# A change to a kernel

A Trainium2 kernel in raw Bass. Each change is traced through the code before it is run; then its result is given, and at the end why.

## The inputs

From the reference program:

~~~python
D_MODEL = 1024
BATCH = 1
SEQ = 512
DEPTH = 1
HEAD_DIM = 64
FOX_HEADS = 8
SB_HEADS = 4
POOL_GROUPS = 4
POOL_WINDOWS = (2, 4, 8, 16)
POOL_GROUP_DIM = 64
FOX_W = FOX_HEADS * HEAD_DIM
SB_W = SB_HEADS * HEAD_DIM
POOL_W = POOL_GROUPS * POOL_GROUP_DIM
D_MIX = FOX_W + POOL_W + SB_W
Q_BLOCK = 128
EPS = 1e-6
NEG = -1e30
IN_SPLITS = (
    FOX_W, FOX_W, FOX_W, FOX_W,
    FOX_HEADS,
    POOL_W, POOL_W,
    SB_W, SB_W, SB_W, SB_W,
)
D_IN = sum(IN_SPLITS)
DEPTH_2 = 2
N_A_LAYERS = DEPTH_2 // 2
N_B_LAYERS = DEPTH_2 - N_A_LAYERS
M_HEADS = 4
M_DV = D_MODEL // M_HEADS
M_DK = M_DV // 2
M_CHUNK = 64
GATE_CAP = 15.0
M_QK_W = M_HEADS * M_DK
M_V_W = M_HEADS * M_DV
M_IN_COLS = 2 * M_QK_W + 2 * M_V_W + 2 * M_HEADS
M_SPLITS = [M_QK_W, 2 * M_QK_W, 2 * M_QK_W + M_V_W, 2 * M_QK_W + 2 * M_V_W, 2 * M_QK_W + 2 * M_V_W + M_HEADS]
A_HEAD_DIM = 64
A_Q_HEADS = D_MODEL // A_HEAD_DIM
A_KV_HEADS = 4
A_GROUP = A_Q_HEADS // A_KV_HEADS
WINDOW = 128
PLE_DIM = 256
def setup_inputs(seed=0):
    out = dict(first_inputs(seed))
    for name, value in second_inputs(seed + 1).items():
        if name != "x":
            out[name + "_2"] = value
    return out
def setup_inputs(seed=0):
    import zlib
    import numpy as np
    out = dict(_drawn_inputs(seed))
    spreads = {}
    factors = {'norm_g': 4.388,
     'q_norm_g': 31.036,
     'k_norm_g': 26.308,
     'pool_scale': 22.882,
     'a_b_igate_2': 200.0,
     'a_head_norm_g_2': 200.0,
     'kv_b_2': 8.0,
     'b_b_q_2': 47.857,
     'b_sinks_2': 8.0,
     'b_b_o_2': 4.247,
     'ple_b_gate_2': 8.0,
     'a_b_fgate_2': 8.0}
    for name, (base, spread) in spreads.items():
        noise = np.random.default_rng([zlib.crc32(name.encode()), seed]).standard_normal(out[name].shape)
        drawn = base * np.exp(spread * noise) if base else spread * noise
        out[name] = __import__('jax').numpy.asarray(drawn.astype(out[name].dtype))
    for name, factor in factors.items():
        out[name] = (out[name] * factor).astype(out[name].dtype)
    return out
~~~

## The kernel

This version passes the check below. Parts that the changes do not touch are left out, as marked.

~~~python
from contextlib import ExitStack
import numpy as np
import concourse.bass as bass
from concourse import mybir
F32 = mybir.dt.float32
F32R = mybir.dt.float32r
I32 = mybir.dt.int32
BF16 = mybir.dt.bfloat16
ACT = mybir.ActivationFunctionType
ALU = mybir.AluOpType
P = 128
T = 512
NT = T // P
D = 1024
KD = D // P
D_FF = 4 * D
HALF_FF = D_FF // 2 // P
HD = 64
FOX_HEADS, SB_HEADS, POOL_GROUPS = 8, 4, 4
M_HEADS, M_DK, M_DV = 4, 128, 256
Q_HEADS, KV_HEADS = 16, 4
# ... lines 22 to 30 left out
ACC = 4
# ... lines 32 to 42 left out
        self.first, self.tiles, self.per_tile, self.reader = first, tiles, per_tile, reader
# ... lines 44 to 46 left out
        self.before = act_before if reader == "act" else dve_before
def plan():
    out, block, act, dve = {}, 0, 0, 0
    for name, tiles, per_tile, reader in PHASES:
# ... lines 51 to 56 left out
def constant_columns():
# ... lines 58 to 86 left out
    at, cols = {}, []
    for name, a in parts.items():
        a = np.asarray(a, np.float32)
        at[name] = (sum(x.shape[1] for x in cols), a.shape[1])
        cols.append(a)
    return at, np.ascontiguousarray(np.concatenate(cols, 1))
CONST_AT, CONSTANTS = constant_columns()
# ... lines 94 to 97 left out
PARAM_AT = {}
for _name, _width in PARAM_WIDTHS:
    PARAM_AT[_name] = (sum(w for _, w in PARAM_AT.values()), _width)
N_PARAMS = sum(w for _, w in PARAM_WIDTHS)
Q_ORDER = [(2 * g + half) * 4 + j for g in range(2) for j in range(4) for half in range(2)]
# ... lines 103 to 116 left out
def early(i, n):
    return isinstance(i, int) and i < n
def build(nc, x, weights, constants, params, positions, ple_in, out, stop=None, probe=None):
    with ExitStack() as ctx:
# ... lines 121 to 125 left out
        A_hi = sb("A_hi", [P, KD, T], F32R)
# ... lines 127 to 131 left out
        PARAM = sb("PARAM", [P, N_PARAMS])
        SUM, SQSUM = sb("SUM", [P, T]), sb("SQSUM", [P, T])
        SQ = sb("SQ", [P, 2, T])
        MEAN, RSTD = sb("MEAN", [P, T]), sb("RSTD", [P, T])
        COS, SIN = sb("COS", [P, T]), sb("SIN", [P, T])
        MIX = sb("MIX", [P, 2, T])
        SMALL = sb("SMALL", [P, 64])
        GK = sb("GK", [P, 2])
        EPS_COL = sb("EPS_COL", [P, 2])
        HOLD, HOLD_ACT = sb("HOLD", [1, 1 + W_SLOTS]), sb("HOLD_ACT", [1, 9])
        IDENT_B, FOX_MASK_B = sb("IDENT_B", [P, P], BF16), sb("FOX_MASK_B", [P, P], BF16)
# ... lines 143 to 148 left out
        with ExitStack() as part:
            QK = sb("QK", [P, 8, T], F32, part)
# ... lines 151 to 154 left out
            with ExitStack() as sub:
# ... lines 156 to 159 left out
                STAGE_Q, STAGE_K = sb("STAGE_Q", [P, T], F32, sub), sb("STAGE_K", [P, T], F32, sub)
                PR, PT = sb("PR", [P, 2, T], F32, sub), sb("PT", [P, 2, T], F32, sub)
                O_T = sb("O_T", [P, NT, P], F32, sub)
# ... lines 163 to 165 left out
            with ExitStack() as sub:
                SP_T = sb("SP_T", [P, NT, T], F32, sub)
                SB_TMP = sb("SB_TMP", [P, 2, T], F32, sub)
                ATT = sb("ATT", [P, NT, T], F32, sub)
        with ExitStack() as part:
# ... lines 171 to 180 left out
            with ExitStack() as sub:
                MK = sb("MK", [P, T], F32, sub)
                DEC = sb("DEC", [P, NT, T], F32, sub)
                DIAG = sb("DIAG", [P, NT, P], F32, sub)
        with ExitStack() as part:
            QK3 = sb("QK3", [P, 10, T], F32, part)
            V3 = sb("V3", [P, NT, 2, P], F32, part)
            RAWQ, ROT = sb("RAWQ", [P, 2, T], F32, part), sb("ROT", [P, T], F32, part)
            STAGE_Q3 = sb("STAGE_Q3", [P, T], F32, part)
            PR3, PT3 = sb("PR3", [P, 2, T], F32, part), sb("PT3", [P, 2, T], F32, part)
            O_T3 = sb("O_T3", [P, NT, P], F32, part)
# ... lines 192 to 198 left out
        PS = ctx.enter_context(nc.psum_tensor("PS", [P, 8, T], F32))
        def const(name, width=None, row=slice(None), skip=0):
            at, full = CONST_AT[name]
            return CONST[row, at + skip:at + skip + (width or full)]
        def param(name, i=0, rows=slice(None)):
            at = PARAM_AT[name][0]
# ... lines 205 to 211 left out
        a_hi, a_lo = sem("a_hi"), sem("a_lo")
# ... lines 213 to 217 left out
        act_own, dve_own = sem("act_own"), sem("dve_own")
# ... lines 219 to 221 left out
        mix_ready = sem("mix_ready")
# ... lines 223 to 229 left out
        sb_scored, sb_soft, sb_sp1, sb_sp, sb_summed, sb_att, sb_weighed = (
            sem("sb_" + n) for n in ("scored", "soft", "sp1", "sp", "summed", "att", "weighed"))
# ... lines 232 to 234 left out
        m_staged, m_scored, m_diag, m_dec, m_w, m_weighed, m_h, m_aggr, m_sd, m_normed, m_turned = (
            sem("m_" + n) for n in ("staged", "scored", "diag", "dec", "w", "weighed", "h", "aggr", "sd", "normed", "turned"))
        rope_swapped, roped = sem("rope_swapped"), sem("roped")
        class Attention:
            def __init__(self, name):
                self.staged = sem(name + "_staged")
                self.scored = sem(name + "_scored")
                self.scores_read = sem(name + "_scores_read")
                self.maxed = sem(name + "_maxed")
                self.exped = sem(name + "_exped")
# ... lines 245 to 247 left out
                self.o_read = sem(name + "_o_read")
                self.pair_turned = sem(name + "_pair_turned")
        FOX, SWA = Attention("fox"), Attention("swa")
        def fox_keys(i):
# ... lines 252 to 258 stand in the diff
            return bass.ds(p * 2 + (at + h), 1)
        H2F = MQK[:].rearrange("p a t -> p (a t)").rearrange("p (h i c) -> p h i c", h=M_HEADS, i=NT)
        class Own:
            def __init__(self, eng, s):
# ... lines 263 to 267 left out
            def wait(self):
                n = self.n
                if self.loop is not None:
                    n = self.start + (self.n - self.start) + self.loop * self.per
                self.eng.wait_ge(self.s, n)
            def enter(self, loop, per):
                self.loop, self.start, self.per = loop, self.n, per
            def leave(self, rounds):
                assert self.n - self.start == self.per, (self.n - self.start, self.per)
                self.n = self.start + rounds * self.per
                self.loop = None
        A_STAGE = {n: i for i, n in enumerate(["norm", "mixed1", "x1", "mixed2", "ln0", "ln1", "ple0", "mixed3",
# ... lines 280 to 282 left out
        def _(sp):
            sp.dma_start(X[:], x).then_inc(x_in, 16)
            sp.dma_start(CONST[:], constants).then_inc(c_in, 16)
            sp.dma_start(PARAM[:], params).then_inc(c_in, 16)
# ... lines 287 to 315 left out
        def _(pe):
            def product(phase, hi, lo, ready, ready_at, tiles_k=KD, beside=None):
# ... lines 318 to 322 left out
                def tile(i, j):
                    bank = j % ACC
                    if not early(i, ACC):
                        pe.wait_ge(sums_read[ph.reader], ph.before + i - ACC + 1)
                    for b in range(per):
                        slot = (ph.first + j * per + b) % W_SLOTS
                        pe.wait_ge(w_lo, i * per + (ph.first + b + 1))
                        for k in range(KD):
# ... lines 331 to 334 left out
                            first, last = kk == 0, kk == per * KD - 1
# ... lines 336 to 346 left out
            def turn_values(phase, at):
                ph = PLAN[phase]
                def turn(i):
                    pe.wait_ge(by_act, ph.before + i + 1)
                    if i >= 2:
                        pe.wait_ge(v_ready, at + i - 1)
                    for t in range(NT):
                        mm = pe.transpose(PS[:, beside_bank(i), t * P:t * P + P], SQ[:, i % 2, t * P:t * P + P],
                                          const("ident"))
                    mm.then_inc(turned, 1)
                return turn
            def angles():
                pe.wait_ge(c_in, 32)
                pe.wait_ge(pos_float, 1)
                pe.matmul(PS[:, 6, :], const("one", row=slice(0, 1)), POS_F[:], start=True, stop=True).then_inc(pos_wide, 1)
            def first_norm():
                pe.wait_ge(sq_added, KD)
                pe.matmul(PS[:, 5, :], const("mean"), SQSUM[:], start=True, stop=True).then_inc(stats_done, 1)
            def head_norm(i):
# ... lines 366 to 368 left out
                pe.matmul(PS[:, beside_bank(i), :], const("head_mean"), SQ[:, i % 2, :], start=True,
                          stop=True).then_inc(qk_ms, 1)
            def spread_rows(rows, n, ready, ready_at, spread, used, banks):
                pe.wait_ge(ready, ready_at)
                for h in range(n):
                    if h >= len(banks):
                        pe.wait_ge(used, h - len(banks) + 1)
                    pe.matmul(PS[:, banks[h % len(banks)], :], const("select", P, slice(0, rows.shape[0]), h * P), rows,
# ... lines 377 to 391 stand in the diff
                        if log_gates is not None:
                            pe.matmul(PS[:, bank, 0:width], ONE_B[:], log_gates(p, h)[:, 0:width], start=False, stop=False)
                        mw = mask.shape[1] if width >= mask.shape[1] else width
                        mm = pe.matmul(PS[:, bank, width - mw:width], IDENT_B[:], mask[:, mask.shape[1] - mw:], start=False,
                                       stop=True)
                        mm.then_inc(S.scored, 1)
                    def transposes(n):
                        first, width = keys(n % NT)
                        pe.wait_ge(S.exped, u(n) + 1)
                        if not early(u(n), 2):
                            pe.wait_ge(S.turned_read, u(n) - 1)
                        for j in range(width // P):
                            mm = pe.transpose(PS[:, 6 + n % 2, j * P:j * P + P], PR_[:, n % 2, j * P:j * P + P],
                                              const("ident"))
                        mm.then_inc(S.turned, 1)
                    def weigh(n):
                        h, i = n // NT, n % NT
                        first, width = keys(i)
                        pe.wait_ge(S.turned_read, u(n) + 1)
                        if not early(u(n), 2):
                            pe.wait_ge(S.o_read, u(n) - 1)
                        for j in range(width // P):
                            mm = pe.matmul(PS[:, n % 2, 0:HD], PT_[:, n % 2, j * P:j * P + P],
                                           values(p, first // P + j, h), start=j == 0, stop=(j + 1) * P == width)
# ... lines 416 to 432 stand in the diff
                    pe.wait_ge(pooled, c + 1)
                    at = PARAM_AT["w_pool"][0] + c * P
                    pe.matmul(PS[:, 3, :], PARAM[:, at:at + P], POOLED[:], start=True, stop=True).then_inc(pool_done, 1)
            def stick_breaking():
                for h in range(SB_HEADS):
                    c, half = h // 2, slice(h % 2 * HD, h % 2 * HD + HD)
# ... lines 439 to 444 left out
                    for j in range(NT):
                        width = T - j * P
                        pe.matmul(PS[:, j, 0:width], const("minus_later"), SP_T[:, j, 0:width], start=False,
                                  stop=True, skip_group_check=True)
                        for i in range(j + 1, NT):
                            pe.matmul(PS[:, j, (i - j) * P:width], const("minus_one"), SP_T[:, i, 0:T - i * P],
                                      start=False, stop=True, skip_group_check=True)
                        pe.matmul(PS[:, j, 0:P], const("ident"), const("before_add"), start=False, stop=True,
                                  skip_group_check=True).then_inc(sb_summed, 1)
                    for j in range(NT):
                        pe.wait_ge(sb_att, NT * h + j + 1)
                        mm = pe.matmul(PS[half, 4 + c, j * P:T], V1[:, j, 4 + c, half], ATT[:, j, 0:T - j * P],
                                       start=j == 0, stop=j == NT - 1, skip_group_check=True)
                    mm.then_inc(sb_weighed, 1)
            def matrix_memory():
                pe.wait_ge(m_rows, 1)
                for t in range(NT):
                    for r in range(2):
                        mm = pe.transpose(PS[:, 6, (t * 2 + r) * M_HEADS:(t * 2 + r + 1) * M_HEADS],
                                          ROWS[:, r * 3, t * P:t * P + P], const("ident", M_HEADS, slice(0, M_HEADS)))
                mm.then_inc(m_cols_turned, 1)
                spread_rows(ROWS[:, 2, :], M_HEADS, m_rows, 1, m_spread, m_spread_read, (4, 5))
                def head(h, round_, first=False):
# ... lines 468 to 473 left out
                    for i in range(NT):
# ... lines 475 to 477 left out
                        for j in range(i + 1):
                            mm = pe.matmul(PS[:, 4 + i, 0:M_DV + 1], DEC[:, j, (i - j) * P:(i - j + 1) * P],
# ... lines 480 to 486 left out
                for f in range(KD):
                    if f >= 2:
                        pe.wait_ge(mix_ready, 2 * KD + f - 1)
                    for t in range(NT):
                        h, c = f // 2, f % 2
                        mm = pe.transpose(PS[:, 4 + f % 2, t * P:t * P + P],
# ... lines 493 to 506 left out
            def embed(l):
# ... lines 508 to 511 left out
                for i in range(KD):
# ... lines 513 to 517 left out
                    for k in range(2):
                        w = slice((quarter * 2 + k) * P, (quarter * 2 + k + 1) * P)
# ... lines 520 to 522 left out
                        mm = pe.matmul(PS[:, i % ACC, :], W_hi[:, slot, w], P_lo[:, k, :], start=False, stop=k == 1)
                    if quarter == 3:
                        mm.then_inc(block_done, 1)
                    else:
                        mm.then_inc(proj_part, 1)
            def rope_swap(i):
# ... lines 529 to 532 left out
                pe.matmul(PS[:, beside_bank(i), :], const("rope"), RAWQ[:, i % 2, :], start=True,
# ... lines 534 to 539 left out
            from_a("v1", "norm", turn_values("v1", 0))
            from_a("silu1", "norm")
            pair = softmax_attention(FOX, fox_keys, (PR, PT, O_T, STAGE_Q, STAGE_K),
                                     lambda p, j, h: V1[:, j, p, h * HD:h * HD + HD], FOX_MASK_B,
                                     lambda p, h: NEG_C[:, p * 2 + h, :])
# ... lines 545 to 553 stand in the diff
            from_a("out1", "mixed1")
            from_a("gates2", "x1")
            from_a("qk2", "x1")
            from_a("v2", "x1", turn_values("v2", 6))
            from_a("o2", "x1")
# ... lines 559 to 564 left out
            embed(0)
            from_a("rope3", "ple0", rope_swap)
            pe.wait_ge(roped, 10)
            from_a("v3", "ple0", turn_values("v3", 14))
            pe.wait_ge(v_ready, 16)
# ... lines 570 to 578 stand in the diff
            embed(1)
        @block.scalar
        def _(act):
            own = Own(act, act_own)
            held = [0]
            def sums(phase, step):
                ph = PLAN[phase]
                def tile(i, j):
                    act.wait_ge(block_done, (i + 1) * int(ph.per_tile) + ph.first)
                    step(i, PS[:, j % ACC, :], ph.before + i)
                grouped(act, ph.tiles, tile, ACC)
            def split(source, k, stage, ready, at):
                act.wait_ge(ready, at)
                act.activation(A_hi[:, k, :], source, ACT.Copy).then_inc(a_hi, 1)
            def hold():
                at = held[0] = held[0] % 8 + 1
                act.activation(HOLD_ACT[:, at:at + 1], HOLD_ACT[:, 0:1], ACT.Copy)
            def log_one_plus_exp(dst, src):
                own(act.activation(dst, src, ACT.Abs))
                own.wait()
                own(act.activation(dst, dst, ACT.Exp, scale=-1.0))
                own.wait()
                return act.activation(dst, dst, ACT.Ln, bias=1.0)
# ... lines 602 to 620 left out
            def head_sd(i):
# ... lines 622 to 624 left out
                act.activation(MIX[:, i % 2, :], PS[:, 4 + i % 2, :], ACT.Sqrt, bias=EPS_COL[:, 0:1]).then_inc(qk_sd, 1)
            def fox_qk(i, bank, at):
                act.activation(QK[:, i, :], bank, ACT.Copy).then_inc(by_act, 1)
                act.wait_ge(by_act, at + 1)
                if i >= 2:
                    act.wait_ge(qk_ms, i - 1)
                act.activation(SQ[:, i % 2, :], QK[:, i, :], ACT.Square).then_inc(qk_sq, 1)
                if i:
                    head_sd(i - 1)
            def read_spread(dst, n, spread, used, banks):
                for h in range(n):
                    act.wait_ge(spread, h + 1)
                    act.activation(dst[:, h, :], PS[:, banks[h % len(banks)], :], ACT.Copy).then_inc(used, 1)
            def sb_pool(i, bank, at):
                if i < 2:
                    act.activation(SBQK[:, i, :], bank, ACT.Copy, scale=QK_SCALE).then_inc(by_act, 1)
                elif i < 4:
                    act.activation(SBQK[:, i, :], bank, ACT.Copy).then_inc(by_act, 1)
                else:
                    act.activation(PX[:, i - 4, PAD:], bank, ACT.Copy).then_inc(by_act, 1)
            def values(at_v, bias=False):
                def step(i, bank, at):
                    if i >= 2:
                        act.wait_ge(turned, at_v + i - 1)
                    if bias:
                        act.activation(SQ[:, i % 2, :], bank, ACT.Identity, bias=param("b_v", i)).then_inc(by_act, 1)
                    else:
                        act.activation(SQ[:, i % 2, :], bank, ACT.Copy).then_inc(by_act, 1)
                return step
            def into(dst, func, bias=None):
                def step(i, bank, at):
# ... lines 656 to 664 stand in the diff
                        _, width = keys(n % NT)
                        act.wait_ge(S.turned, u(n) + 1)
# ... lines 667 to 693 stand in the diff
                    for j in range(NT):
                        width = T - j * P
                        act.wait_ge(sb_scored, NT * h + j + 1)
                        if NT * h + j >= 2:
                            act.wait_ge(sb_sp1, NT * h + j - 1)
                        tmp = SB_TMP[:, j % 2, 0:width]
                        log_one_plus_exp(tmp, PS[:, j, 0:width]).then_inc(sb_soft, 1)
                    for j in range(NT):
                        width = T - j * P
# ... lines 703 to 705 left out
                        act.activation(ATT[:, j, 0:width], PS[:, j, 0:width], ACT.Exp).then_inc(sb_att, 1)
                    if h % 2:
                        c = h // 2
                        split(MIX[:, c, :], 6 + c, 1, mix_ready, 8 + 6 + c + 1)
            def memory_gates(i, bank, at):
                act.activation(MG[:, 0, :], bank[0:36], ACT.Identity, bias=param("b_gates", 0, slice(0, 36))).then_inc(by_act, 1)
                act.wait_ge(by_act, at + 1)
                act.activation(MG[:, 1, :], MG[:, 0, :], ACT.Tanh, scale=1.0 / CAP).then_inc(m_tanh, 1)
                act.wait_ge(m_capped, 1)
                fg = slice(32, 32 + M_HEADS)
                log_one_plus_exp(MG[fg, 0, :], MG[fg, 2, :]).then_inc(m_soft, 1)
                act.wait_ge(m_log_f, 1)
                act.activation(ROWS[:, 3, :], MG[fg, 1, :], ACT.Copy).then_inc(m_shifted, 1)
            def matrix_memory():
# ... lines 720 to 722 left out
                act.activation(MCOL[:, :, 1, :], cols[:, :, 1, :], ACT.Exp, scale=-1.0).then_inc(m_cols, 1)
                act.wait_ge(m_cols, 1)
                read_spread(NEG_M, M_HEADS, m_spread, m_spread_read, (4, 5))
                def head(h, first=False):
# ... lines 727 to 732 left out
                    for j in range(NT):
# ... lines 734 to 737 left out
                        if j + 1 < NT:
                            act.activation(DEC[:, j, P:T - j * P], NEG_M[:, h, (j + 1) * P:T], ACT.Exp,
                                           bias=u).then_inc(m_dec, 1)
# ... lines 741 to 744 left out
                act.activation(SMALL[:, 16:32].rearrange("p (h i) -> p h i", h=M_HEADS), AGGR[:, :, :, 1], ACT.Sqrt,
                               bias=EPS_COL[:, 1:2]).then_inc(m_sd, 1)
# ... lines 747 to 762 left out
            def mlp(l):
                for half, letter in enumerate("ab"):
                    base = HALF_FF * (2 * l + half)
                    def hidden(i, bank, at):
# ... lines 767 to 772 left out
                        act.activation(H_hi[:, i, :], SQR[:, slot, :], ACT.Copy).then_inc(h_hi, 1)
                    ph = PLAN[f"up{l}{letter}"]
                    at_j = [0]
                    def tile(i, j):
                        at_j[0] = j
                        act.wait_ge(block_done, i + (ph.first + 1))
# ... lines 779 to 781 left out
            def embed(l):
# ... lines 783 to 786 left out
                act.activation(P_hi[:], SQ[:], ACT.Copy).then_inc(p_hi, 1)
# ... lines 788 to 794 left out
            def rope(i, bank, at):
                if i >= 2:
                    act.wait_ge(roped, i - 1)
                act.activation(RAWQ[:, i % 2, :], bank, ACT.Identity, bias=param("b_rope", i)).then_inc(by_act, 1)
# ... lines 799 to 802 left out
            head_sd(7)
            act.wait_ge(fox_rows, 3)
            for part in range(3):
                act.dma_start(NEG_C[part:part + 1, :, :], FF_PART[:, part, :]).then_inc(fox_gates_in, 16)
# ... lines 807 to 818 stand in the diff
            act.wait_ge(block_done, PLAN["out1"].last)
            for k in range(KD):
                split(X[:, k, :], k, 2, by_dve, PLAN["out1"].before + k + 1)
            sums("gates2", memory_gates)
            sums("qk2", into(lambda i: MQK[:, 2 * i if i < M_HEADS else 2 * (i - M_HEADS) + 1, :], ACT.Copy))
# ... lines 824 to 826 left out
            squares("out2", 0)
            layer_norm(0, "mix_g0", "mix_b0", "ln0")
            mlp(0)
            embed(0)
# ... lines 831 to 842 stand in the diff
            embed(1)
            act.wait_ge(out_done, 16 * KD)
        @block.vector
        def _(dve):
            own = Own(dve, dve_own)
            def low_part(k, stage_at, source):
                dve.wait_ge(a_hi, k + (stage_at + 1))
                dve.tensor_tensor(A_lo[:, k, :], source, A_hi[:, k, :].bitcast(F32), ALU.subtract).then_inc(a_lo, 1)
# ... lines 851 to 858 left out
            def angles():
# ... lines 860 to 867 left out
                own(dve.tensor_scalar(ANG[:], PS[:, 6, :], const("inv_freq"), None, ALU.mult))
                own.wait()
                own(dve.tensor_scalar(TURN[:], ANG[:], 1.0 / two_pi, magic, ALU.mult, ALU.add))
                own.wait()
                own(dve.tensor_scalar(TURN[:], TURN[:], magic, None, ALU.subtract))
                own.wait()
                for c in (c1, c2, c3):
                    own(dve.scalar_tensor_tensor(out=ANG[:], in0=TURN[:], scalar=-c, in1=ANG[:], op0=ALU.mult, op1=ALU.add))
                    own.wait()
# ... lines 877 to 893 left out
            def first_norm():
# ... lines 895 to 899 left out
                for k in range(KD):
                    mix_slot(k, 0)
                    dve.scalar_tensor_tensor(out=MIX[:, k % 2, :], in0=X[:, k, :], scalar=param("norm_g", k), in1=RSTD[:],
                                             op0=ALU.mult, op1=ALU.mult).then_inc(mix_ready, 1)
# ... lines 904 to 909 left out
            def fox_gates():
# ... lines 911 to 913 left out
                own.wait()
                own(running_sum(FF[:, 1, :], FF[:, 2, :]))
                own.wait()
                own(dve.tensor_scalar(FF[:, 0, :], FF[:, 1, :], -1.0, None, ALU.mult))
                own.wait()
                for part in range(3):
                    dve.tensor_copy(FF_PART[:, part, :], FF[:, 0, :]).then_inc(fox_rows, 1)
                    if part < 2:
                        dve.wait_ge(fox_rows, part + 1)
                        own(dve.tensor_tensor(FF[:, 0, :], FF[:, 0, :], FF_PART[:, part, :], ALU.subtract))
                        own.wait()
            def fox_qk():
                for i in range(8):
                    dve.wait_ge(qk_sd, i + 1)
                    own(dve.reciprocal(MIX[:, i % 2, :], MIX[:, i % 2, :]))
                    own.wait()
                    g = GK[:, 0:1] if i < 4 else param("k_norm_g")
                    dve.scalar_tensor_tensor(out=QK[:, i, :], in0=QK[:, i, :], scalar=g, in1=MIX[:, i % 2, :],
                                             op0=ALU.mult, op1=ALU.mult).then_inc(qk_normed, 1)
            def store_values(at_v, n, dst):
                for i in range(n):
# ... lines 935 to 941 stand in the diff
                        h, i = n // NT, n % NT
                        dve.wait_ge(S.weighed, u(n) + 1)
                        total = SMALL[:, 4 + n % 4:5 + n % 4]
                        if sinks:
                            own(dve.tensor_tensor(total, total, SMALL[:, 8 + n % 4:9 + n % 4], ALU.add))
                            own.wait()
                        own(dve.reciprocal(SMALL[:, 14 + n % 2:15 + n % 2], total))
                        own.wait()
                        dve.tensor_scalar(O_[:, i, h * HD:h * HD + HD], PS[:, n % 2, 0:HD], SMALL[:, 14 + n % 2:15 + n % 2],
                                          None, ALU.mult).then_inc(S.o_read, 1)
# ... lines 952 to 958 stand in the diff
                            dve.tensor_scalar(SMALL[:, n % 4:n % 4 + 1], SMALL[:, 12 + n % 2:13 + n % 2],
                                              sinks(p, n // NT), -1.0, ALU.max, ALU.mult).then_inc(S.maxed, 1)
# ... lines 961 to 977 stand in the diff
                for c in range(2):
                    src, dst = PX[:, c, :], 0
                    steps = POOL_WINDOWS[2 * c + 1].bit_length() - 1
                    for s in range(steps):
                        rows = slice(HD, P) if s == steps - 1 else slice(0, P)
                        own.wait()
# ... lines 984 to 986 left out
                    own.wait()
# ... lines 988 to 990 left out
                    own(dve.tensor_scalar(POOLED[0:HD, :], WIN[0:HD, narrow, PAD:], const("inv_window", 1, slice(0, HD), c),
                                          None, ALU.mult))
                    own(dve.tensor_scalar(POOLED[HD:P, :], WIN[HD:P, wide, PAD:], const("inv_window", 1, slice(HD, P), c),
                                          None, ALU.mult))
                    own.wait()
                    own(dve.tensor_tensor(POOLED[:, 0:PAD], POOLED[:, 0:PAD], const("count_fix", PAD, skip=c * PAD), ALU.mult))
                    own.wait()
# ... lines 998 to 1000 left out
                    dve.scalar_tensor_tensor(out=MIX[:, c, :], in0=PS[:, 3, :], scalar=param("pool_scale", c),
                                             in1=G1[:, 4 + c, :], op0=ALU.mult, op1=ALU.mult).then_inc(mix_ready, 1)
                    low_part(4 + c, 8, MIX[:, c, :])
            def stick_breaking():
                for h in range(SB_HEADS):
                    for j in range(NT):
                        width = T - j * P
                        dve.wait_ge(sb_soft, NT * h + j + 1)
                        dve.scalar_tensor_tensor(out=SP_T[:, j, 0:width], in0=PS[:, j, 0:width], scalar=0.0,
                                                 in1=SB_TMP[:, j % 2, 0:width], op0=ALU.max, op1=ALU.add).then_inc(sb_sp1, 1)
# ... lines 1011 to 1113 left out
            def matrix_memory():
# ... lines 1115 to 1160 left out
                for f in range(KD):
                    dve.wait_ge(m_turned, f + 1)
                    mix_slot(f, 24)
                    dve.scalar_tensor_tensor(out=MIX[:, f % 2, :], in0=PS[:, 4 + f % 2, :], scalar=param("head_g", f),
                                             in1=O2[:, f, :], op0=ALU.mult, op1=ALU.mult).then_inc(mix_ready, 1)
                    if f:
                        low_part(f - 1, 24, MIX[:, (f - 1) % 2, :])
                low_part(KD - 1, 24, MIX[:, (KD - 1) % 2, :])
            def rope():
                ph = PLAN["rope3"]
                for i in range(10):
                    s = 1.0 if i < 2 else QK_SCALE
                    dve.wait_ge(rope_swapped, i + 1)
                    own(dve.scalar_tensor_tensor(out=QK3[:, i, :], in0=RAWQ[:, i % 2, :], scalar=s, in1=COS[:],
# ... lines 1175 to 1179 left out
                    own.wait()
                    dve.tensor_tensor(QK3[:, i, :], QK3[:, i, :], ROT[:], ALU.add).then_inc(roped, 1)
            prepare()
            dve.wait_ge(c_in, 32)
            dve.tensor_copy(IDENT_B[:], const("ident"))
            dve.tensor_copy(FOX_MASK_B[:], const("fox_mask"))
            dve.tensor_copy(BAND_MASK_B[:], const("band_mask"))
            dve.tensor_copy(ONE_B[:], const("one", P, slice(0, 3)))
            own(dve.tensor_scalar(GK[:, 0:1], param("q_norm_g"), QK_SCALE, None, ALU.mult))
            angles()
            first_norm()
            fox_gates()
            fox_qk()
# ... lines 1193 to 1203 stand in the diff
            for k in range(KD):
                low_part(k, KD * A_STAGE["x1"], X[:, k, :])
            memory_gates()
            store_values(6, 8, lambda i: V2[:, :, i // 2, i % 2 * P:i % 2 * P + P])
            matrix_memory()
            residual("out2", 0, ALPHA)
            layer_norm(0, KD * A_STAGE["ln0"])
            mlp(0)
            layer_norm(1, KD * A_STAGE["ln1"])
            embed(0)
# ... lines 1214 to 1227 stand in the diff
            layer_norm(3, KD * A_STAGE["ln3"])
            embed(1)
def _blocks(w):
    k, m = w.shape
# ... lines 1232 to 1237 left out
def lay_out(a):
# ... lines 1239 to 1262 left out
    def col(v, at=0):
# ... lines 1264 to 1272 left out
    sinks = np.broadcast_to(a["b_sinks_2"][0][np.array(Q_ORDER)][None, :], (P, Q_HEADS))
# ... lines 1274 to 1309 left out
~~~

## The check

Each version is built for the chip and then run in the instruction-level simulator with its race detector on. The run must end, and the outputs must be finite and agree with the reference within bounds. A version can fail by a data race, a semaphore race, a deadlock, NaN or inf, wrong values, a read of memory that it has not written, or a refusal by the build. The simulator fills memory that was never written with NaN and refuses most reads of bytes that still belong to an earlier tile.

## Change 1, to the kernel above

~~~diff
--- before.py
+++ after.py
@@ -252,7 +252,10 @@
             return 0, (i + 1) * P
         def swa_keys(i):
             return (0, P) if i == 0 else ((i - 1) * P, 2 * P)
-        def sink_at(p, h, g):
+        def sinks_at(p):
+            at = PARAM_AT["sinks"][0]
+            return slice(at + 2 * p, at + 2 * p + 2) if isinstance(p, int) else bass.ds(p * 2 + at, 2)
+        def sink_at(p, h):
             at = PARAM_AT["sinks"][0]
             if isinstance(p, int):
                 return slice(at + 2 * p + h, at + 2 * p + h + 1)
@@ -377,15 +380,20 @@
                               start=True, stop=True).then_inc(spread, 1)
             def softmax_attention(S, keys, stage, values, mask, log_gates=None):
                 PR_, PT_, O_, Q_, K_ = stage
-                def pair(p, k_tile, stages):
+                def turn_outputs(p):
+                    pe.wait_ge(S.o_read, p * 8 + 8)
+                    for t in range(NT):
+                        mm = pe.transpose(PS[:, 2, t * P:t * P + P], O_[:, t, :], const("ident"))
+                    mm.then_inc(S.pair_turned, 1)
+                def pair(p, k_tile, stages, first=False):
                     def u(n):
                         return p * 8 + n
                     def scores(n):
                         h, i = n // NT, n % NT
                         first, width = keys(i)
-                        bank = 4 + n % 2
-                        if not early(u(n), 2):
-                            pe.wait_ge(S.exped, u(n) - 1)
+                        bank = 3 + n % 3
+                        if n >= 3:
+                            pe.wait_ge(S.exped, u(n) - 2)
                         half = slice(h * HD, h * HD + HD)
                         pe.matmul(PS[:, bank, 0:width], Q_[half, i * P:i * P + P], k_tile[half, first:first + width],
                                   start=True, stop=False)
@@ -416,17 +424,17 @@
                         mm.then_inc(S.weighed, 1)
                     pe.wait_ge(S.staged, stages)
                     scores(0)
+                    scores(1)
                     for n in range(8):
-                        if n + 1 < 8:
-                            scores(n + 1)
+                        if n + 2 < 8:
+                            scores(n + 2)
                         transposes(n)
                         if n:
                             weigh(n - 1)
+                        if n == 1 and not first:
+                            turn_outputs(p - 1)
                     weigh(7)
-                    pe.wait_ge(S.o_read, u(8))
-                    for t in range(NT):
-                        mm = pe.transpose(PS[:, 2, t * P:t * P + P], O_[:, t, :], const("ident"))
-                    mm.then_inc(S.pair_turned, 1)
+                pair.turn_outputs = turn_outputs
                 return pair
             def pool_product():
                 for c in range(2):
@@ -545,9 +553,10 @@
             pe.wait_ge(fox_gates_in, 48)
             pe.wait_ge(v_ready, 6)
             pe.wait_ge(by_act, PLAN["silu1"].act_before + 8)
-            pair(0, STAGE_K, 2)
+            pair(0, STAGE_K, 2, first=True)
             with pe.Fori(1, 4) as p:
                 pair(p, STAGE_K, p * 2 + 2)
+            pair.turn_outputs(3)
             pool_product()
             pe.wait_ge(a_lo, KD * 1 + 6)
             stick_breaking()
@@ -570,9 +579,10 @@
             for g in range(2):
                 pair = softmax_attention(SWA, swa_keys, (PR3, PT3, O_T3, STAGE_Q3, None),
                                          lambda p, j, h: V3[:, j, g, h * HD:h * HD + HD], BAND_MASK_B)
-                pair(4 * g, QK3[:, g, :], 4 * g + 1)
+                pair(4 * g, QK3[:, g, :], 4 * g + 1, first=g == 0)
                 with pe.Fori(4 * g + 1, 4 * g + 4) as p:
                     pair(p, QK3[:, g, :], p + 1)
+            pair.turn_outputs(7)
             from_a("out3", "mixed3")
             layer_stats(2)
             mlp(1)
@@ -656,9 +666,20 @@
                     b = {} if bias is None else {"bias": param(bias, i)}
                     act.activation(dst(i), bank, func, **b).then_inc(by_act, 1)
                 return step
-            def softmax_attention(S, keys, stage, tiles, mixed_at, a_at, sinks):
+            def softmax_attention(S, keys, stage, mixed_at, sinks=None):
                 PR_, PT_, Q_, K_ = stage
-                def pair(p, stage_key=None, first=False):
+                def place(p, query, key=None, first=False):
+                    if not first:
+                        act.wait_ge(S.scored, p * 8)
+                        hold()
+                    act.activation(Q_[:], query, ACT.Copy).then_inc(S.staged, 1)
+                    if key is not None:
+                        act.activation(K_[:], key, ACT.Copy).then_inc(S.staged, 1)
+                def mixed(p):
+                    act.wait_ge(mix_ready, p + (mixed_at + 1))
+                    hold()
+                    act.activation(A_hi[:, p, :], MIX[:, 0, :], ACT.Copy).then_inc(a_hi, 1)
+                def pair(p, place_next=None, first=False):
                     def u(n):
                         return p * 8 + n
                     def copy(n):
@@ -667,27 +688,29 @@
                         if not early(u(n), 2):
                             act.wait_ge(S.weighed, u(n) - 1)
                         act.activation(PT_[:, n % 2, 0:width], PS[:, 6 + n % 2, 0:width], ACT.Copy).then_inc(S.turned_read, 1)
-                    if not first:
-                        act.wait_ge(S.scored, u(0))
-                        hold()
-                    act.activation(Q_[:], tiles(p), ACT.Copy).then_inc(S.staged, 1)
-                    if stage_key is not None:
-                        act.activation(K_[:], stage_key, ACT.Copy).then_inc(S.staged, 1)
+                    if sinks:
+                        if not first:
+                            act.wait_ge(S.o_read, u(0) - 2)
+                            hold()
+                        own(act.activation(SMALL[:, 40:42], sinks(p), ACT.Copy))
+                        own.wait()
                     for n in range(8):
                         _, width = keys(n % NT)
                         act.wait_ge(S.maxed, u(n) + 1)
                         neg_max = SMALL[:, n % 4:n % 4 + 1]
                         if sinks:
-                            hold()
-                            act.activation(SMALL[:, 8 + n % 4:9 + n % 4], sinks(p, n // NT), ACT.Exp, bias=neg_max)
-                        act.activation(PR_[:, n % 2, 0:width], PS[:, 4 + n % 2, 0:width], ACT.Exp, bias=neg_max,
+                            act.activation(SMALL[:, 8 + n % 4:9 + n % 4], SMALL[:, 40 + n // NT:41 + n // NT], ACT.Exp,
+                                           bias=neg_max)
+                        act.activation(PR_[:, n % 2, 0:width], PS[:, 3 + n % 3, 0:width], ACT.Exp, bias=neg_max,
                                        accum_out=SMALL[:, 4 + n % 4:5 + n % 4]).then_inc(S.exped, 1)
                         if n:
                             copy(n - 1)
+                        if n == 3 and not first:
+                            mixed(p - 1)
+                        if n == 6 and place_next:
+                            place_next(p + 1)
                     copy(7)
-                    act.wait_ge(mix_ready, p + (mixed_at + 1))
-                    hold()
-                    act.activation(A_hi[:, p, :], MIX[:, 0, :], ACT.Copy).then_inc(a_hi, 1)
+                pair.place, pair.mixed = place, mixed
                 return pair
             def stick_breaking():
                 for h in range(SB_HEADS):
@@ -807,12 +830,16 @@
             sums("sbpool1", sb_pool)
             sums("v1", values(0))
             sums("silu1", into(lambda i: G1[:, i, :], ACT.Silu))
-            pair = softmax_attention(FOX, fox_keys, (PR, PT, STAGE_Q, STAGE_K), lambda p: QK[:, p, :], 8, 8, None)
+            pair = softmax_attention(FOX, fox_keys, (PR, PT, STAGE_Q, STAGE_K), 8)
             act.wait_ge(qk_normed, 8)
             act.wait_ge(fox_gates_in, 48)
-            pair(0, QK[:, 4, :], True)
-            with act.Fori(1, 4) as p:
-                pair(p, QK[:, p + 4, :])
+            place = lambda p: pair.place(p, QK[:, p, :], QK[:, p + 4, :])
+            pair.place(0, QK[:, 0, :], QK[:, 4, :], first=True)
+            pair(0, place, first=True)
+            with act.Fori(1, 3) as p:
+                pair(p, place)
+            pair(3)
+            pair.mixed(3)
             for c in range(2):
                 split(MIX[:, c, :], 4 + c, 1, mix_ready, 8 + 4 + c + 1)
             stick_breaking()
@@ -831,12 +858,16 @@
             sums("rope3", rope)
             sums("v3", values(14, True))
             act.wait_ge(roped, 10)
-            for g in range(2):
-                pair = softmax_attention(SWA, swa_keys, (PR3, PT3, STAGE_Q3, None), lambda p: QK3[:, p + 2, :], 24, 24,
-                                         lambda p, h: PARAM[:, sink_at(p, h, g)])
-                pair(4 * g, None, g == 0)
-                with act.Fori(4 * g + 1, 4 * g + 4) as p:
-                    pair(p)
+            pair = softmax_attention(SWA, swa_keys, (PR3, PT3, STAGE_Q3, None), 24, lambda p: PARAM[:, sinks_at(p)])
+            place = lambda p: pair.place(p, QK3[:, p + 2, :])
+            pair.place(0, QK3[:, 2, :], first=True)
+            pair(0, place, first=True)
+            with act.Fori(1, 7) as p:
+                own.enter(p - 1, 1)
+                pair(p, place)
+                own.leave(6)
+            pair(7)
+            pair.mixed(7)
             squares("out3", 2)
             layer_norm(2, "mix_g1", "mix_b1", "ln2")
             mlp(1)
@@ -935,7 +966,7 @@
                     dve.wait_ge(turned, at_v + i + 1)
                     dve.tensor_copy(dst(i), PS[:, 4 + i % 2, :].rearrange("p (t f) -> p t f", t=NT)).then_inc(v_ready, 1)
             def softmax_attention(S, keys, O_, a_at, sinks, gate):
-                def pair(p):
+                def pair(p, first_pair=False):
                     def u(n):
                         return p * 8 + n
                     def finish(n):
@@ -952,7 +983,7 @@
                     for n in range(8):
                         first, width = keys(n % NT)
                         dve.wait_ge(S.scored, u(n) + 1)
-                        dve.tensor_reduce(SMALL[:, 12 + n % 2:13 + n % 2], PS[:, 4 + n % 2, 0:width],
+                        dve.tensor_reduce(SMALL[:, 12 + n % 2:13 + n % 2], PS[:, 3 + n % 3, 0:width],
                                           mybir.AxisListType.X, ALU.max).then_inc(S.scores_read, 1)
                         dve.wait_ge(S.scores_read, u(n) + 1)
                         if sinks:
@@ -961,17 +992,25 @@
                         else:
                             dve.tensor_scalar(SMALL[:, n % 4:n % 4 + 1], SMALL[:, 12 + n % 2:13 + n % 2],
                                               -1.0, None, ALU.mult).then_inc(S.maxed, 1)
-                        if n >= 2:
-                            finish(n - 2)
-                    finish(6)
-                    finish(7)
+                        if n == 2 and not first_pair:
+                            mix(p - 1)
+                        if n == 4 and not first_pair:
+                            low_part(p - 1, a_at, MIX[:, 0, :])
+                        if n >= 3:
+                            finish(n - 3)
+                    for n in (5, 6, 7):
+                        finish(n)
+                def mix(p):
                     dve.wait_ge(a_lo, p + a_at)
                     dve.wait_ge(S.pair_turned, p + 1)
                     if gate:
                         dve.tensor_tensor(MIX[:, 0, :], PS[:, 2, :], gate(p), ALU.mult).then_inc(mix_ready, 1)
                     else:
                         dve.tensor_copy(MIX[:, 0, :], PS[:, 2, :]).then_inc(mix_ready, 1)
+                def mixed(p):
+                    mix(p)
                     low_part(p, a_at, MIX[:, 0, :])
+                pair.mixed = mixed
                 return pair
             def pool():
                 own(dve.memset(WIN[:, :, 0:PAD], 0.0))
@@ -1193,11 +1232,12 @@
             store_values(0, 6, lambda i: V1[:, :, i, :])
             pair = softmax_attention(FOX, fox_keys, O_T, 8, None, lambda p: G1[:, p, :])
             dve.wait_ge(by_act, PLAN["silu1"].act_before + 8)
-            pair(0)
+            pair(0, True)
             with dve.Fori(1, 4) as p:
                 own.enter(p - 1, 8)
                 pair(p)
                 own.leave(3)
+            pair.mixed(3)
             pool()
             stick_breaking()
             residual("out1")
@@ -1214,14 +1254,14 @@
             dve.wait_ge(angle_done, 1)
             rope()
             store_values(14, 2, lambda i: V3[:, :, i, :])
-            for g in range(2):
-                pair = softmax_attention(SWA, swa_keys, O_T3, KD * A_STAGE["mixed3"],
-                                         lambda p, h: PARAM[:, sink_at(p, h, g)], None)
-                pair(4 * g)
-                with dve.Fori(4 * g + 1, 4 * g + 4) as p:
-                    own.enter(p - (4 * g + 1), 16)
-                    pair(p)
-                    own.leave(3)
+            pair = softmax_attention(SWA, swa_keys, O_T3, KD * A_STAGE["mixed3"], lambda p, h: PARAM[:, sink_at(p, h)],
+                                     None)
+            pair(0, True)
+            with dve.Fori(1, 8) as p:
+                own.enter(p - 1, 16)
+                pair(p)
+                own.leave(7)
+            pair.mixed(7)
             residual("out3", 2, ALPHA, "b_o")
             layer_norm(2, KD * A_STAGE["ln2"])
             mlp(1)
~~~

### Trace

1. The hunks in diff order.
 - `sinks_at(p)` is added and `sink_at` loses `g`. Both index PARAM columns.
 - PE: score banks go from `4 + n % 2` to `3 + n % 3` (3, 4, 5). The wait becomes `if n >= 3: wait_ge(S.exped, u(n) - 2)`. Scores run two ahead. `turn_outputs(p - 1)` moves into the next pair after n == 1, writing bank 2.
 - PE callers: `first=True` for the first pair, and a trailing `turn_outputs(3)` or `(7)`.
 - ACT: `place` (Q_, K_; S.staged) runs at n == 6 of the previous pair. `mixed(p - 1)` (A_hi; a_hi) runs at n == 3. Sinks are copied to SMALL[40:42], and exp reads bank `3 + n % 3`.
 - ACT callers: Fori(1, 3) and Fori(1, 7), the latter with `own.enter(p - 1, 1)`.
 - DVE: reads bank `3 + n % 3`, `finish` lags three, `mix(p - 1)` at n == 2, `low_part` at n == 4.
 - DVE callers: Fori(1, 4) with 8 own increments, and Fori(1, 8) with 16.

2. PE scores across pairs. In pair p, scores 0, 1 and 2 go to banks 3, 4 and 5 with no exped wait. The previous pair's last users are n=5 (bank 5), n=6 (bank 3) and n=7 (bank 4). Are their exp reads finished? PE's `transposes(7)` waited `S.exped >= u(7) + 1`, all 8 of that pair, before `weigh(7)`. That wait is on the same queue ahead of the new scores. DVE's reduce reads precede maxed, which precedes exped. Inside the pair, n=3 waits u(3)-2 = u(0)+1, so exp 0 has freed bank 3. At n=7 the wait is u(7)-2 = u(4)+1, and bank 4 was used by n=4. These close.

3. Other banks: transposes use 6 and 7, weigh uses 0 and 1, outputs use 2. Bank 3 is new to attention. Its earlier FOX users are the accumulating phases (ACC = 4, banks 0 to 3). PE waits `by_act >= silu1.act_before + 8` before pair 0, so silu1's reads are done. `v_ready` 6 covers banks 4 and 5. After FOX, `pool_product` writes bank 3; `pool_done` follows `pooled`, which DVE raises after its own attention. The last bank 3 exp (n=6) was covered by PE's exped wait. For SWA, `roped` 10 and `v_ready` 16 come first; v3's ACT reads use banks 0 and 1 for two tiles and are implied by `turned`. The ten rope3 tiles use all four banks, and roped 10 follows their reads. This closes.

4. Staging. `place(p+1)` runs on ACT after exp 6 and copy(5): it waits `S.scored >= (p+1)*8`, meaning scores 0 to 7 of pair p. Can PE reach scores(7) before ACT moves on? scores(7) is issued at n=5 and needs exped u(5), that is exps 0 to 4. Before it, n=4 runs transposes(4), needing exped 5 and turned_read u(4)-1 = copies 0 to 2, and weigh(3), needing turned_read u(4) = copies through 3 and o_read u(3)-1, i.e. finish(1). ACT has issued exp 6 and copy 5. copy(5) needs `turned` through transposes(5), which PE issues just after scores(7) in iteration 5. No cycle. Q_ and K_ are read only by scores, so the overwrite is ordered. Staged counts for FOX: pair p waits 2p+2, and place raises two each. SWA: p+1, and `4*g+1` at p=4 agrees.

5. `turn_outputs(p-1)` on PE, after weigh(0) at n=1, waits `o_read >= 8p`, all finishes of p-1. DVE issues the last of those at the end of pair p-1, needing only weigh(7) of p-1. No cycle. DVE `mix(p-1)` at n=2 of pair p comes before finish(0), and waits pair_turned p. PE reaches turn_outputs after scores(3) and transposes(1). scores(2) and scores(3) need exped u(0)+1; transposes(1) needs exped u(1)+1, which needs maxed 0 and 1, raised by DVE before the mix. transposes(1) also needs turned_read u(1)-1 = u(0), previous copies. weigh(0) needs turned_read u(0)+1, copy(0), issued by ACT after exp 1, and o_read u(0)-1, the previous pair's. So DVE gets through.

6. O_ reuse: finish(0) of pair p writes `O_[:, 0, 0:64]` at DVE n=3, after the mix that waited on pair_turned p. PE's transposes of O_ have completed then. For pair 0 nothing is pending. Bank 2 rewritten by turn_outputs(p) after mix(p-1) read it: turn_outputs(p) waits o_read 8(p+1), whose finishes complete after the DVE mix in its strict FIFO, as finish(7) waits many later semaphores. In addition low_part(p-1) waits on a_hi, which followed mix_ready. This closes.

7. MIX slot 0: mix(p) writes MIX after `wait a_lo >= p + a_at`, i.e. low_part(p-1) is done. ACT's A_hi read of MIX precedes a_hi, which low_part awaited. ACT mixed(p-1) sits after copy(2) at n=3 and waits mix_ready `p-1+mixed_at+1`. DVE reaches mix at n=2 after maxed 2, so exp 3 is not required for it; ACT exp 3 needs maxed 3, which DVE issues after mix at n=3. scores(3) was already issued. DVE low_part at n=4 waits a_hi `p-1+a_at+1`. ACT raises it after exp 3 and copy(2). copy(2) needs transposes(2), needing exped 3 and turned_read u(2)-1, copy(0), so fine; DVE finish(0) at n=3 needs weighed 0, fine.

8. DVE at n=4 waits scored u(4)+1 first. scores(4) is at PE n=2, after turn_outputs, needing exped u(4)-2 = 2 exps. At n=7, scores(7) comes in PE n=5; PE before it runs weigh(3), needing o_read u(3)-1 = u(2), finishes 0 and 1. DVE runs finish(n-3) at the end of n, so finish(1) precedes the n=5 reduce, and by then weigh(1) and weigh(2) are ahead on PE. transposes(4) needs exped 5, so maxed at n=4, before finish(1). The scores that DVE's n=6 waits for is scores(6), in PE's iteration 4 before weigh(3). Fine. Tail: weigh(6) at n=7 needs o_read u(5), finish(4), which DVE runs at n=7. weigh(7) needs finish(5); that needs only weigh(5). No cycle.

9. SMALL lifetimes with finish lagging three. neg_max column n%4: DVE writes n at maxed while exp n-4 is the old reader. Is exp n-4 done? scores(n) waited exped u(n-3)+1, so scored n implies it. For n = 0 to 2 of pair p, the previous exps are implied by scores following transposes(7). Columns 12/13: same-engine, ordered by DVE's `scores_read` waits. Total column 4 + n%4: ACT exp n overwrites what finish(n-4) reads. DVE maxed n is issued after finish(n-4), which ran at iteration n-1, and maxed follows it in FIFO; finish(n-4)'s reads of `total` are followed by `own.wait`. Across pairs finish 5 to 7 end before the next maxed. Sink column 8 + n%4 follows likewise.

10. Is column 14 + n%2 safe? DVE only: finish(n)'s reciprocal writes what finish(n-2)'s tensor_scalar read, in FIFO on one engine with waited ops between. Closed.

11. SMALL[40:42]: the new ACT copy writes columns 40 and 41, readers are ACT exps. Width is 64, and the m_ phase columns shown end at 32. The overwrite in pair p follows `o_read >= u(0) - 2`, i.e. finish(5) of p-1, which shows exp 5 complete. Exps 6 and 7 read column 41. The Exp sink for n = 6 and 7 has no semaphore of its own, but copy(7) precedes the new write: it waited on `turned` 8, and so on exped of exp 7 of the pair, which completes later on the same FIFO than the sink exps. So prior reads are done when copy(7) passes. The detector needs an observed ordering: ACT waits turned, raised by PE after exped. Ordered.

12. The sink exp writes column 8 + n%4, with no increment; DVE reads it in finish after weighed, via exped from a later ACT instruction. This is the same transitive link as before. The removed `hold()` ahead of the sink exp needs thought: hold is a filler instruction after a wait. It preceded an instruction that reads a sink pointer or `neg_max`. The HOLD body writes an otherwise unread column. Does removing it leave an immediate read hazard? neg_max is written by DVE and awaited through maxed; the FOX exp already had no hold after the same wait. In the place code a hold follows each runtime wait, likely tied to register addresses. The new sink exp has no `p`-dependent address, so the hold has no address role left here.

13. `own` accounting on ACT: each looped SWA pair does one own increment, `own.enter(p - 1, 1)`, `leave(6)` covering p = 1 to 6. Pair 0 adds one before, pair(7) one after. Wait value in the loop: n + (p-1)*1. With start s after pair 0, the p=1 wait is s+1 and p=6 is s+6; leave sets s+6; pair 7 waits s+7. Right. ACT `own` is a runtime-offset expression of the kind DVE already uses. FOX has `sinks=None`, so no own increment. DVE SWA: 16 per pair (8 finishes of two), loop of seven, leave(7). FOX: 8 per pair.

14. Indices. `sinks_at` for register p gives `bass.ds(p*2 + at, 2)`; p now runs 0 to 7, so columns run 0 to 15 of 16 sinks. Formerly g was in `sink_at`; its use of g, if any, is in the lines around `bass.ds(p * 2 + (at + h), 1)`, which shows none. `place(p)` with register p+1 slices `QK[:, p + 1, :]` and `QK[:, p + 5, :]`: p=3 gives 3 and 7. SWA `QK3[:, p + 2]` at p=7 gives 9 of 10. From `pair(0, place)` p+1 is the int 1. In mix, `gate(p - 1)` gives `G1[:, p - 1, :]`, legal for a register expression. `A_hi[:, p - 1, :]` and `low_part(p - 1, ...)` use `k + (stage_at + 1)` on an expression, as before with p.

15. A_hi overwrite. FOX mixed(0) now comes later, so it is no earlier than before. A_hi and A_lo final counts remain: mixed(3) on ACT precedes `split(MIX...)`, and DVE's `pair.mixed(3)` precedes `pool`. DVE pair.mixed(7) waits a_lo, pair_turned 8 and a_hi; ACT pair.mixed(7) follows pair(7). PE's turn_outputs(7) precedes out3. The pool's PARAM and WIN work is after.

16. PE in SWA, g=1: `pair(4, ..., first=False)` calls turn_outputs(3) with int p, using the shared O_T3. Its values lambda closes over g, called while g is current. The loops' register p with `turn_outputs(p - 1)` waits `(p-1)*8 + 8`. `early(u(n), 2)` for p=4 is false. Score waits at n >= 3 in pair 0 are ints of at least 1.

17. Does the ACT-side o_read wait hang? Pair p waits u(0) - 2 = 8p - 2, finish(5) of p-1. DVE issues finish(5) after maxed 7, needing weigh(5) from PE at n=6, which needs copies ACT has done. At that point ACT is past copy(7). No cycle. With sink reads replaced by column 41, the exp for n=4 to 7 uses 40 + 1. Correct.

18. Weighing: no overlap found without an order. The riskiest access is the reuse of score banks 3 to 5 with no exped wait for n < 3 in a new pair, closed by `pe.wait_ge(S.exped, u(n) + 1)` in transposes(7). The next is SMALL[40:42], closed by copy(7)'s `S.turned` wait. What remains open is unseen code touching bank 3 or SMALL 40 and 41, which the printed lines do not indicate. The forecast is a pass.

Verdict before the run: it passes the check (chance of passing: 77 in 100).

### Result

The version passed the check.

## Why change 1 passed

A near version failed with a data race:

~~~text
RaceCondition: Single-core race (core 0)
READ(SMALL) without proper synchronization with prior op WRITE(SMALL) which is Activation instruction #561, but this READ is only synchronized with Activation instructions through #559.
Prior Instruction I-8146 : ACT Activation out=[dt.float32@SMALL_set+40:[[64, 128], [1, 2]]] in=[dt.float32@PARAM_set:R[Activation_tmp_8144][[395, 128], [1, 2]], 0, 1, 0] func=ActivationFunctionType.Copy  update:S[act_own]++1
[cut]
~~~

From that version to this one:

~~~diff
--- before.py
+++ after.py
@@ -864,5 +864,7 @@
             pair(0, place, first=True)
             with act.Fori(1, 7) as p:
+                own.enter(p - 1, 1)
                 pair(p, place)
+                own.leave(6)
             pair(7)
             pair.mixed(7)
~~~

The place that could most easily have broken is the new sink copy on ACT, `own(act.activation(SMALL[:, 40:42], sinks(p), ACT.Copy))`, whose result the next Exp on the same engine reads. `own.wait()` must wait for that copy's own increment. Inside `act.Fori(1, 7)` the code is traced once, so the count is right on every trip only if `own` knows the loop: `wait` adds `self.loop * self.per` only when `self.loop is not None`.

`own.enter(p - 1, 1)` and `own.leave(6)` supply this. With s the count after pair 0, trip p waits for s + 1 + (p - 1), so s+1 to s+6; pair(7) waits for s+7.

The near version lacks these two lines. Its looped wait stays at s+1, already met after the first trip, and its pair(7) would wait for s+2. The message names a READ of SMALL against the WRITE of `SMALL_set+40` by an Activation copy with a register-addressed PARAM source and `update:S[act_own]++1`: that is the looped copy, followed by a read synchronised only through #559, not #561. The reader's line is cut; likely the sink Exp reading column 40 or 41. The message does not print the reader's engine; the only printed lines that read columns 40 and 41 are the sink Exps on ACT, so the read is taken to be on the writer's own engine, and the checker still asks for a semaphore wait there.

The trace in hindsight. Step 13 decided it: it recounted `enter`/`leave` and found s+1 to s+6, then s+7, exactly what the near version loses. Step 5 has one false statement: it says that scores(2) needs exped u(0)+1, but `if n >= 3:` gives scores(2) no exped wait, as step 2 says; that wait belongs to scores(3) and to transposes(0), so the conclusion of step 5 stands. Step 14 is loose where it says "p=3 gives 3 and 7": that counts the argument of `place`, while its slices p + 1 and p + 5 count the loop register, which is 2 there. Step 18 ranked the score banks as riskiest and closed SMALL[40:42] there by copy(7)'s `S.turned` wait; that covers the overwrite, while the read after the write rests on step 13. Step 12 guessed at the purpose of `hold()` ("likely tied to register addresses"); its body is printed, its purpose is not, and the pass shows only that the checker accepts the removal here. Step 14 on `sink_at` rests on printed lines, none of which uses `g` in its body. Step 3 on bank 3 leaned partly on left-out lines; the pass settles it for the simulator.

To carry over. When a counted same-engine wait is added inside a hardware loop, check that its target grows by the increments per trip and that the count after the loop includes all trips.
